# A change to a kernel

A Trainium2 kernel in raw Bass. Each change is traced through the code before it is run; then its result is given, and at the end why.

## The inputs

From the reference program:

~~~python
D_MODEL = 1024
BATCH = 1
SEQ = 256
DEPTH = 2
HEAD_DIM = 64
N_SB = 6
N_DSA = 6
N_IDX = 8
IDX_DIM = 64
TOPK_MAX = 256
N_HG = 4
HG_DK = 128
HG_DV = 64
D_FF = 4 * D_MODEL
ROPE_THETA = 500000.0
ROT_DIM = HEAD_DIM // 4
Q_BLOCK = 128
HG_CHUNK = 64
EPS = 1e-6
F_MIN = 1e-12
NEG = -1e30
W_SB = N_SB * HEAD_DIM
W_DSA = N_DSA * HEAD_DIM
W_HF = N_HG * HG_DK
W_HV = N_HG * HG_DV
IDX_SCALE = (IDX_DIM * N_IDX) ** -0.5
SPLITS = (W_SB, W_SB, W_SB,
          W_DSA, HEAD_DIM, HEAD_DIM,
          N_IDX * IDX_DIM, IDX_DIM, N_IDX,
          W_HF, W_HF, W_HV, W_HV,
          D_MODEL, D_MODEL, D_MODEL)
D_IN = sum(SPLITS)
N_MIXERS = 2
N_HY_LAYERS = (DEPTH + 1) // 2
N_AT_LAYERS = DEPTH // 2
D_MIX = D_MODEL
MEM_LEN = 256
MEM_HEADS = 4
D_MEM = MEM_HEADS * HEAD_DIM
D_MAIN = D_MIX - D_MEM
N_Q_HEADS = D_MAIN // HEAD_DIM
N_KV_HEADS = 4
GQA_GROUP = N_Q_HEADS // N_KV_HEADS
GRID_W = 64
ROPE_THETA_2 = 10000.0
ROPE_AXIS_DIM = HEAD_DIM // 2
HY_ORDER = 2
HY_SHORT = 3
def setup_inputs(seed=0):
    out = dict(first_inputs(seed))
    for name, value in second_inputs(seed + 1).items():
        if name != "x":
            out[name + "_2"] = value
    return out
def setup_inputs(seed=0):
    import zlib
    import numpy as np
    out = dict(_drawn_inputs(seed))
    spreads = {}
    factors = {'qn_dsa': 8.0,
     'kn_dsa': 8.0,
     'hgrn_lb': 3.936,
     'hgrn_onorm': 5.246,
     'ffn_norm_g_2': 3.47,
     'mem_norm_g_2': 8.0,
     'final_norm_g_2': 2.868,
     'hy_filt_b1_2': 5.543,
     'hy_filt_b2_2': 7.032,
     'hy_filt_freq_2': 8.0,
     'at_q_norm_g_2': 8.0,
     'at_k_norm_g_2': 8.0}
    for name, (base, spread) in spreads.items():
        noise = np.random.default_rng([zlib.crc32(name.encode()), seed]).standard_normal(out[name].shape)
        drawn = base * np.exp(spread * noise) if base else spread * noise
        out[name] = __import__('jax').numpy.asarray(drawn.astype(out[name].dtype))
    for name, factor in factors.items():
        out[name] = (out[name] * factor).astype(out[name].dtype)
    return out
~~~

## The kernel

This version passes the check below. Parts that the changes do not touch are left out, as marked.

~~~python
import math
from contextlib import ExitStack, contextmanager
import numpy as np
import concourse.bass as bass
from concourse import mybir
F32 = mybir.dt.float32
I32 = mybir.dt.int32
ALU = mybir.AluOpType
ACT = mybir.ActivationFunctionType
AX = mybir.AxisListType.X
P = 128
T = 256
NT = T // P
D = 1024
ND = D // P
DEPTH = 2
HD = 64
# ... lines 18 to 25 left out
ROT = HD // 4
# ... lines 27 to 38 left out
D_MAIN = 768
NM = D_MAIN // P
N_QH, N_KV, N_MEM = 12, 4, 4
N_EXP = 16
# ... lines 43 to 46 left out
ORD = 2
NC2 = ORD * D_MAIN
SLOTS = 6
MORE = 6
SLOT = 3072
TINY = -3.0e38
class Counter:
    def __init__(self, prog, name, start=0):
        self.prog, self.name, self.count = prog, name, start
        self.sem = prog.nc.alloc_semaphore(name)
        prog.counters.append(self)
    def mark(self):
        return Mark(self, self.count, self.prog.loop)
class Mark:
    def __init__(self, counter, count, loop):
        self.counter, self.count, self.loop = counter, count, loop
# ... lines 63 to 75 left out
        self.prog, self.eng, self.name = prog, eng, name
        self.sig = Counter(prog, "s_" + name)
# ... lines 78 to 91 left out
    def done(self, inst, counter=None):
        s = counter or self.sig
        inst.then_inc(s.sem, 1)
        s.count += 1
        return s.mark()
# ... lines 97 to 99 left out
class Program:
    def __init__(self, nc, per_iteration):
# ... lines 102 to 107 left out
        self.sp = Engine(self, nc.sync, "sp")
        self.engines = (self.pe, self.act, self.dve, self.pool)
        self.used = Counter(self, "used", SLOTS)
        nc.tensor.sem_inc(self.used.sem, SLOTS)
        self.landed = [Counter(self, f"landed{i}") for i in range(SLOTS + MORE)]
        self.ring = nc.alloc_sbuf_tensor("ring", [P, SLOTS, SLOT], F32)
# ... lines 114 to 118 left out
    def meet(self):
        marks = [e.sig.mark() for e in self.engines] + [self.used.mark()]
        for e in self.engines:
            e(*[m for m in marks if m.count])
        self.free_marks = [[] for _ in range(4)]
# ... lines 124 to 142 left out
    def dma(self, engine, name, pairs, *after):
        s = Counter(self, f"in_{name}")
        engine(*after)
        for to, of in pairs:
            engine.eng.dma_start(to, of).then_inc(s.sem, 16)
            s.count += 16
        return s.mark()
    def unit(self, src, rows, cols):
        slot = self.order.pop(0)
        self.order.append(slot)
        ring, at = slot
# ... lines 154 to 161 left out
    def grow(self, more):
        self.pe.eng.sem_inc(self.used.sem, MORE)
        self.used.count += MORE
        self.order += [(more, i) for i in range(MORE)]
# ... lines 166 to 168 left out
    def take(self):
        i = self.free_order.pop(0)
        self.pe(*self.free_marks[i])
        return i, self.psum[:, i, :, :]
    def give(self, i, *marks):
        self.free_marks[i] = list(marks)
        self.free_order.append(i)
class Kernel:
    def __init__(self, nc, per_iteration, ins, consts, out, probe=None):
        self.nc, self.ins, self.c, self.out = nc, ins, consts, out
        self.prog = Program(nc, per_iteration)
        p = self.prog
        self.PE, self.A, self.V, self.G = p.pe, p.act, p.dve, p.pool
        self.probes = probe
        self.room, self.names, self.fillers = ExitStack(), {}, []
    def probe(self, name, ap, *after):
        if self.probes is not None:
            o = self.nc.dram_tensor("dbg_" + name, tuple(ap.shape), F32, kind="ExternalOutput").ap()
            self.probes.append("dbg_" + name)
            m = self.prog.dma(self.G, "dbg_" + name, [(o, ap)], *after)
            self.G(m)
    def sb(self, name, shape, dt=F32):
        self.names[name] = self.names.get(name, 0) + 1
        name += f"_{self.names[name]}" if self.names[name] > 1 else ""
        return self.room.enter_context(self.nc.sbuf_tensor(name, shape, dt))
# ... lines 194 to 205 stand in the diff
        m = V.done(V.eng.tensor_scalar(out, ss, 1.0 / n, EPS, ALU.mult, ALU.add))
        A(m)
        m = A.done(A.eng.activation(out, out, ACT.Sqrt))
        V(m)
        return V.done(V.eng.reciprocal(out, out))
# ... lines 211 to 213 left out
    def normed_rows(self, x, xn, *after):
        V, A = self.V, self.A
        self.sqrt_table()
        V(*after)
        for tt in range(NT):
            A(*after[tt:tt + 1])
            m = A.done(A.eng.activation(xn[:, tt, :], x[:, tt, :], ACT.Square,
                                        accum_out=self.ss[:, tt:tt + 1]))
        m = self.rstd(self.ss[:, 0:NT], D, self.rs[:, 0:NT], m)
        A(m)
        V(m)
        for tt in range(NT):
            rs = self.rs[:, tt:tt + 1]
            mv = V.done(V.eng.tensor_scalar(xn[:, tt, 0:D // 2], x[:, tt, 0:D // 2], rs, None, ALU.mult))
            ma = A.done(A.eng.activation(xn[:, tt, D // 2:], x[:, tt, D // 2:], ACT.Copy, scale=rs))
        return mv, ma
    def turned(self, xn, xT, gain, *after):
        PE, A, V, p = self.PE, self.A, self.V, self.prog
# ... lines 232 to 255 left out
        for _ in range(n):
# ... lines 257 to 262 left out
    def project_T(self, src, xT, cols, evacuate):
        PE, p = self.PE, self.prog
        u = self.unit(src, ND, cols)
        n = cols // P
        i, ps = p.take()
        for c in range(n):
            o = ps[:, c // 2, (c % 2) * T:(c % 2) * T + T]
            for d in range(ND):
                if d == ND // 2:
                    PE(*self.xT_late)
                last = PE.eng.matmul(o, u[:, d, c * P:(c + 1) * P], xT[:, d, :],
                                     start=d == 0, stop=d == ND - 1)
        m = PE.done(last, p.used)
        flat = ps.rearrange("p a (b t) -> p (a b) t", t=T)[:, 0:n, :]
        p.give(i, *evacuate(n, flat, m))
    def project(self, src, xT, cols, evacuate):
        PE, p = self.PE, self.prog
        u = self.unit(src, ND, cols)
        i, ps = p.take()
# ... lines 282 to 289 left out
    def copy_to(self, dst, engine=None, scale=None):
        at = [0]
        def evacuate(n, ps, m):
            o = dst[:, at[0]:at[0] + n, :]
            at[0] += n
            return [self.copy(o, ps, m, engine, scale)]
        return evacuate
    def copy(self, o, i, m, engine=None, scale=None):
        engine = engine or self.A
        engine(m)
        if engine is self.A:
            r = engine.done(engine.eng.activation(o, i, ACT.Copy, scale=1.0 if scale is None else scale))
        elif scale is None:
            r = engine.done(engine.eng.tensor_copy(o, i))
        else:
            r = engine.done(engine.eng.tensor_scalar(o, i, scale, None, ALU.mult))
        self.m_copy = r
        return r
    def accumulate(self, srcs, lhsT, x, ready):
        PE, V, p = self.PE, self.V, self.prog
        PE(*ready(0))
        i, pa = p.take()
        j, pb = p.take()
        pair = (pa, pb)
        for n, (src, at, rows) in enumerate(srcs):
            PE(*(ready(n) if n else ()))
            u = self.unit(src, rows, D)
            end = n == len(srcs) - 1
            steps = [(r, tt) for r in range(rows) for tt in range(NT)]
            if end:
                steps.sort(key=lambda s: s[1])
            for r, tt in steps:
                for h in range(2):
                    last = PE.eng.matmul(pair[tt][:, h, :], lhsT[:, at + r, tt * P:(tt + 1) * P],
                                         u[:, r, h * 512:(h + 1) * 512],
                                         start=n == 0 and r == 0, stop=end and r == rows - 1)
                if end and (r, tt) == (rows - 1, 0):
                    m0 = PE.done(last)
            m1 = PE.done(last, p.used)
        marks = []
        for tt, m in ((0, m0), (1, m1)):
            V(m)
            marks.append(V.done(V.eng.tensor_tensor(x[:, tt, :], x[:, tt, :],
                                                    pair[tt].rearrange("p a b -> p (a b)"), ALU.add)))
        p.give(i, marks[0])
        p.give(j, marks[1])
        return marks
    def row_panels(self, w, n, first=0):
        out, at = [], first
        while at < n:
            r = min(3, n - at)
            out.append((w[at * P:(at + r) * P, :], at, r))
            at += r
        return out
    def setup(self):
        p, c, ins, sb = self.prog, self.c, self.ins, self.sb
        PE, A, V, G = self.PE, self.A, self.V, self.G
        self.ident = sb("ident", [P, P])
        self.x = sb("x", [P, NT, D])
        self.xT = sb("xT", [P, ND, T])
        self.xn = sb("xn", [P, NT, D])
# ... lines 351 to 354 left out
        m_x = p.dma(A, "x", [(self.x[:, :, :], ins["x"][0].rearrange("(a p) d -> p a d", p=P))])
        self.m_ident = p.dma(A, "ident", [(self.ident[:, :], c["ident"])])
        rows, at = [], 0
        self.col = {}
        for name in ("norm_mix", "norm_mlp", "hgrn_lb", "mix_norm_g_2", "ffn_norm_g_2", "mem_norm_g_2"):
            a = ins[name]
            n = math.prod(a.shape) // P
            flat = a.rearrange("a (b p) -> (a b) p", p=P) if len(a.shape) == 2 else a.rearrange("(b p) -> b p", p=P)
            rows.append((at, n, flat))
# ... lines 364 to 370 stand in the diff
        m = p.dma(p.sp, "rows", pairs)
        PE(m, self.m_ident)
        i, ps = p.take()
        PE.eng.transpose(ps[:, 0, 0:at], rowbuf[0:at, 0, :], self.ident[0:at, 0:at])
        m = PE.done(PE.eng.transpose(ps[:, 0, P:P + n_short], rowbuf[0:n_short, 1, :],
                                     self.ident[0:n_short, 0:n_short]))
        V(m)
        V.done(V.eng.tensor_copy(self.par[:, 0, 0:at], ps[:, 0, 0:at]))
        m_par = V.done(V.eng.tensor_copy(self.par[:, 1, 0:n_short], ps[:, 0, P:P + n_short]))
        p.give(i, m_par)
        self.m_par = m_par
        self.m_x = m_x
    def gains(self, name, l=0):
        at = self.col[name] + l * ND
        return self.par[:, 0, at:at + ND]
    def block1_memory(self):
        sb, p, c, A, G = self.sb, self.prog, self.c, self.A, self.G
        self.gate = sb("gate", [P, 4 * ND, T])
        self.mixT = sb("mixT", [P, ND, T])
# ... lines 390 to 397 left out
        self.work = sb("work", [P, NT, T])
        self.top8 = sb("top8", [P, NT, 8])
# ... lines 400 to 409 left out
        self.ones = sb("ones", [P, T])
# ... lines 411 to 420 left out
        V = self.V
# ... lines 422 to 432 left out
        at = self.col["hgrn_lb"]
# ... lines 434 to 454 left out
    def layer_vectors(self, l):
        p, V, G, ins = self.prog, self.V, self.G, self.ins
# ... lines 457 to 467 left out
    def held_back(self, t, *marks):
        G = self.G
# ... lines 470 to 472 left out
        PE, A, V, p = self.PE, self.A, self.V, self.prog
        PE(self.m_sqk)
        i, ps = p.take()
# ... lines 476 to 489 left out
        V.done(V.eng.scalar_tensor_tensor(out=e, in0=z, scalar=0.0, in1=e, op0=ALU.max, op1=ALU.add))
# ... lines 491 to 496 left out
    def sb_weights(self, c):
        PE, A, G = self.PE, self.A, self.G
        i, ps, e, m = self.sb_state[c]
# ... lines 500 to 516 left out
        PE, p = self.PE, self.prog
        e, m = self.sb_state[c]
        PE(m, self.m_sv)
        i, ps = p.take()
# ... lines 521 to 533 left out
    def branch(self, k, w, nrow, oT, after):
        PE, V, G, p = self.PE, self.V, self.G, self.prog
# ... lines 536 to 560 left out
    def dsa_rows(self):
        V, G = self.V, self.G
# ... lines 563 to 602 left out
    def dsa_turn(self):
        PE, p, d = self.PE, self.prog, self.dsa
# ... lines 605 to 613 left out
        for g in range(0, 9, 4):
# ... lines 615 to 621 left out
            flat = ps.rearrange("p a (b t) -> p (a b) t", t=T)
# ... lines 623 to 632 left out
    def dsa_index(self, tt):
        PE, A, V, G, p = self.PE, self.A, self.V, self.G, self.prog
# ... lines 635 to 637 left out
        hs = 4 if tt else 8
# ... lines 639 to 667 left out
    def dsa_select(self):
        V = self.V
# ... lines 670 to 674 left out
        for r in range(K_TOP // 8):
            src = self.score if r == 0 else self.work
            for tt in range(NT):
                if r:
                    V.eng.wait_ge(step, n_step - 1)
                V.eng.max(out=self.top8[:, tt, :], in_=src[:, tt, 0:(tt + 1) * P]).then_inc(step, 1)
# ... lines 681 to 697 left out
    def dsa_attend(self, tt):
        PE, A, V, p = self.PE, self.A, self.V, self.prog
# ... lines 700 to 702 left out
        slots = [0, 2, 1, 3, 4, 5] if tt else [0, 2, 4, 1, 3, 5]
# ... lines 704 to 735 left out
        for kt in range(tt + 1):
# ... lines 737 to 746 left out
        i, ps = p.take()
# ... lines 748 to 761 left out
        A, V = self.A, self.V
# ... lines 763 to 776 left out
    def hg_level(self, m_, w, free):
        A, V = self.A, self.V
        def halves(t):
# ... lines 780 to 794 left out
        PE, V, p = self.PE, self.V, self.prog
# ... lines 796 to 817 left out
    def hg_small(self):
        PE, V, p = self.PE, self.V, self.prog
        part = self.gatebuf
# ... lines 821 to 866 left out
        PE, A, V, p = self.PE, self.A, self.V, self.prog
        self.fill()
        PE(self.m_att, self.m_hvg)
        i, ps = p.take()
# ... lines 871 to 893 left out
        i, ps = p.take()
# ... lines 895 to 901 left out
    def mlp(self, l, ds):
        A, V, G, p, ins = self.A, self.V, self.G, self.prog, self.ins
        xn = self.normed_rows(self.x, self.xn, *self.m_xs)
        ready = self.turned(self.xn, self.xT, self.gcur[:, ND:], *xn)
        self.PE(*ready)
        hid, at = self.gate, [0]
        self.hid_marks = []
        def evacuate(n, ps, m):
            o = hid[:, at[0]:at[0] + n, :]
            at[0] += n
# ... lines 912 to 914 left out
            self.hid_marks.append(V.done(V.eng.tensor_tensor(o, o, o, ALU.mult)))
            return [m]
        w = ins["w_up"][ds(l, 1), :, :].rearrange("a d n -> (a d) n")
        for c in range(0, D_FF, 384):
            n = min(384, D_FF - c)
            self.project_T(w[:, c:c + n], self.xT, n, evacuate)
        w = ins["w_down"][ds(l, 1), :, :].rearrange("a d n -> (a d) n")
        self.m_xs = self.accumulate(self.row_panels(w, D_FF // P), hid, self.x,
                                    lambda n: [self.hid_marks[n]])
        self.sqrt_table()
    def block1(self):
        p, ins, A, V, PE = self.prog, self.ins, self.A, self.V, self.PE
        self.block1_memory()
# ... lines 928 to 934 stand in the diff
        self.topk_step = p.nc.alloc_semaphore("topk_step")
        with p.loop_of("layers", DEPTH) as l:
            self.sb_state, self.sb_free = {}, [None, None]
            self.hw_free = [None, None]
            self.m_sc = [None] * NT
            self.m_rel = self.m_lg = self.m_pt = None
            self.m_mix = {}
            xn = self.normed_rows(self.x, self.xn)
# ... lines 943 to 945 left out
            ready = self.turned(self.xn, self.xT, self.gcur[:, 0:ND], *xn)
            PE(*ready)
            w = ins["w_in"][ds(l, 1), :, :].rearrange("a d n -> (a d) n")
            xT = self.xT
            self.project_T(w[:, C_SQ:C_SQ + 384], xT, 384, self.copy_to(self.sqT, scale=HD ** -0.5))
            self.project_T(w[:, C_SK:C_SK + 384], xT, 384, self.copy_to(self.skT))
            self.m_sqk = self.m_copy
            def evac(dst):
                def f(ps, m):
                    self.m_ev = self.copy(dst, ps, m)
# ... lines 956 to 973 left out
            at = [0]
# ... lines 975 to 1020 left out
            self.fillers[4:4] = [
                lambda: self.project(w[:, C_HI:C_HI + 256], xT, 256, evac(self.hvg[:, :, 0:256])),
                lambda: self.project(w[:, C_HI + 256:C_HI + 512], xT, 256, silu_hg)]
# ... lines 1024 to 1034 left out
            b_hg = self.branch(2, br["w_br_hgrn"], 2, self.hg_oT, lambda: [m_hg])
            next(b_hg)
            next(b_hg)
            self.m_xs = self.accumulate(self.row_panels(br["w_out"], ND), self.mixT, self.x,
                                        lambda n: [self.m_mix[4 if n else 0]])
            self.mlp(l, ds)
# ... lines 1041 to 1052 stand in the diff
        pairs = [(self.router[:, i], ins["router_w_2"][i].rearrange("(c p) e -> p c e", p=P)) for i in range(DEPTH)]
        self.m_c2 = p.dma(G, "consts2", pairs + [(self.iota[:, :], c["iota"])])
        self.att_free = [None, None]
    def memory_units(self):
# ... lines 1057 to 1065 stand in the diff
        out, last_job = [], None
        for n, job in enumerate(jobs + [None]):
            k, was = n % 2, (n - 1) % 2
            if job:
                tt, qT, kT, v, oT = job
                i, ps = p.take()
# ... lines 1072 to 1081 left out
            if last_job:
# ... lines 1083 to 1086 left out
                for kt in range(NT):
# ... lines 1088 to 1092 left out
                mv = self.copy(pt[:, 1].rearrange("p h q -> p (h q)"), pt_ps[:, 1, :], m, V)
# ... lines 1094 to 1104 left out
            if last_job:
                PE(ma, mv)
                j, o_ps = p.take()
                for h in range(4):
                    o = slice((h % 2) * HD, (h % 2 + 1) * HD)
                    q = (h % 2) * 2 + h // 2
                    for kt in range(NT):
                        last = PE.eng.matmul(o_ps[o, h % 2, (h // 2) * P:(h // 2 + 1) * P], v1(kt, h), pt[:, kt, q, :],
                                             start=kt == 0, stop=kt == NT - 1)
                m = PE.done(last)
                out = []
                for b, e in ((0, A), (1, V)):
                    o = slice(b * HD, (b + 1) * HD)
                    out.append(self.copy(oT1[o, :, tt1 * P:(tt1 + 1) * P],
# ... lines 1119 to 1122 left out
    def attend(self, jobs):
        for out in self.attend_steps(jobs):
            pass
        return out
    def half(self, h):
# ... lines 1128 to 1135 stand in the diff
        big = 1.5 * 2.0 ** 23
        hi = 6.28125
        V(m)
        V.done(V.eng.tensor_scalar(h, ps, bias, freq, ALU.add, ALU.mult))
        V(V.last)
        V.done(V.eng.tensor_scalar(tmp, h, 1 / (2 * math.pi), big, ALU.mult, ALU.add))
        V(V.last)
        V.done(V.eng.tensor_scalar(tmp, tmp, big, None, ALU.subtract))
        for part in (hi, 2 * math.pi - hi):
            V(V.last)
            V.done(V.eng.scalar_tensor_tensor(out=h, in0=tmp, scalar=-part, in1=h, op0=ALU.mult, op1=ALU.add))
# ... lines 1147 to 1151 left out
    def hyena_filters(self):
        p, ins, c, sb = self.prog, self.ins, self.c, self.sb
        PE, A, V, G = self.PE, self.A, self.V, self.G
        with self.scope():
            featsT = sb("featsT", [N_FEAT, T])
            w1 = sb("w1", [N_FEAT, FILT])
# ... lines 1158 to 1165 stand in the diff
            ones = self.mainT[:, 7, 0:P]
            mem = sb("mem", [P, NT, D])
            n = NT * 2 * 384
            taps, mag = (self.flat(t)[:, 0:n].rearrange("p (a d n) -> p a d n", a=NT, d=2) for t in (self.xn, mem))
            rn = self.flat(self.mainT)[:, 0:384]
            skip = self.spec_i0[0:1, :]
# ... lines 1172 to 1178 stand in the diff
            m_ones = V.done(V.eng.memset(ones, 1.0))
            A(m_mem)
            V(m_mem)
            xn = self.normed_rows(mem, self.xn)
            A(*xn)
            PE(*self.turned(self.xn, self.xT, self.gains("mem_norm_g_2"), *xn))
# ... lines 1185 to 1193 left out
            PE(m_ones, self.m_dft)
            m_mag = m_taps = None
            m_filt = []
            for o in range(ORD):
                for q in range(2):
                    blk = slice(o * D_MAIN + q * 384, o * D_MAIN + (q + 1) * 384)
                    for tt in range(NT):
                        i, ps = p.take()
                        for d in range(2):
                            at = (2 * o + d) * D_MAIN + q * 384
# ... lines 1204 to 1263 left out
    def spectrum(self, z, zf, m):
        PE, A, V, p = self.PE, self.A, self.V, self.prog
        PE(*m)
        marks = []
        for fc in range(4):
# ... lines 1269 to 1276 left out
            marks.append(m)
        return marks
    def filtered(self, o, zf, pf, tmp, marks):
        V, G = self.V, self.G
        sp = self.spec
        V(*marks)
        G(*marks, V.last)
        for b in range(2):
            c = slice(b * 384, (b + 1) * 384)
            k = slice(o * D_MAIN + b * 384, o * D_MAIN + (b + 1) * 384)
            for f in range(2):
                mg = G.done(G.eng.tensor_tensor(tmp[:, f, c], zf[:, 2 + f, c], sp[:, 2 + f, k], ALU.mult))
            V.done(V.eng.tensor_tensor(pf[0][:, :, c], zf[:, 0:2, c], sp[:, 0:2, k], ALU.mult))
            V.done(V.eng.tensor_tensor(pf[1][:, :, c], zf[:, 0:2, c], sp[:, 2:4, k], ALU.mult))
            V(V.last, mg)
            V.done(V.eng.tensor_tensor(pf[0][:, :, c], pf[0][:, :, c], tmp[:, :, c], ALU.subtract))
            V(V.last)
            V.done(V.eng.tensor_tensor(tmp[:, 0, c], zf[:, 2, c], self.spec_i0[:, k], ALU.mult))
            V.done(V.eng.tensor_tensor(tmp[:, 1, c], zf[:, 3, c], sp[:, 1, k], ALU.mult))
            V(V.last)
            yield V.done(V.eng.tensor_tensor(pf[1][:, :, c], pf[1][:, :, c], tmp[:, :, c], ALU.add))
    def hyena(self):
# ... lines 1299 to 1313 stand in the diff
            PE(*self.turned(self.xn, self.xT, self.gains("mix_norm_g_2", 0), *self.m_xn))
            w = ins["hy_w_in_2"][0]
            sw = self.par[:, 1, :]
            uc_marks = {}
            def streams(c0):
                def f(n, ps, m):
                    m = self.copy(uT[:, c0:c0 + n, 1:T + 1], ps, m, A)
                    V(m)
                    for k in range(c0, c0 + n):
                        o = ucT[:, k, :]
                        V.done(V.eng.tensor_scalar(o, uT[:, k, 0:T], sw[:, k:k + 1], None, ALU.mult))
                    for j in (1, 2):
                        for k in range(c0, c0 + n):
                            V(V.last)
                            uc_marks[k] = V.done(V.eng.scalar_tensor_tensor(
                                out=ucT[:, k, :], in0=uT[:, k, j:j + T], scalar=sw[:, j * NU + k:j * NU + k + 1],
                                in1=ucT[:, k, :], op0=ALU.mult, op1=ALU.add))
# ... lines 1331 to 1333 left out
            for c0 in order:
                self.project_T(w[:, c0 * P:(c0 + 3) * P], self.xT, 384, streams(c0))
            chunks = list(range(NM)) + list(range(2 * NM, 3 * NM))
# ... lines 1337 to 1351 left out
            pf = [ucT[:, k:k + NM, :].rearrange("p a b -> p (a b)").rearrange("p (a b) -> p a b", a=2) for k in (0, 2 * NM)]
            z = xv[:, :, D_MAIN:]
            A(*uc_marks.values())
            halves = list(self.filtered(0, zf, pf, tmp, self.spectrum(z, zf, xv_marks)))
            self.project_T(w[:, NU * P:NU * P + 256], self.xT, 256, self.copy_to(self.cqT))
            PE(self.m_copy)
            xz = []
            for b in range(2):
                PE(halves[b])
                i, ps = p.take()
                for tt in range(NT):
                    for fc in range(4):
                        last = PE.eng.matmul(ps[:, tt, 0:384], self.idft[:, fc, tt * P:(tt + 1) * P],
                                             pf[fc // 2][:, fc % 2, b * 384:(b + 1) * 384], start=fc == 0, stop=fc == 3)
# ... lines 1366 to 1369 left out
                p.give(i, m)
                xz.append(m)
            cross = self.attend_steps(self.cross_jobs(0))
            next(cross)
            marks = self.spectrum(z, zf, xz)
# ... lines 1375 to 1408 stand in the diff
            tmp = sb("tmp3", [P, 4, 512])
            dup = sb("dup", [P, NT, N_KV, 2, HD])
            qT = sb("qT", [P, NM, T])
            kT = sb("kT", [P, N_KV, T])
            m_in = p.dma(G, "gqa", [
                (gain[:, 0, :], ins["at_q_norm_g_2"].broadcast_to((P, HD))),
                (gain[:, 1, :], ins["at_k_norm_g_2"].broadcast_to((P, HD))),
                (cs[:, :, :, :, :], self.c["axial"])])
            PE(*self.turned(self.xn, self.xT, self.gains("mix_norm_g_2", 1), *self.m_xn))
            w = ins["at_w_in_2"][0]
            V(m_in)
            def rows(c0, heads, k):
# ... lines 1421 to 1428 left out
                m = V.done(V.eng.tensor_reduce(ss.rearrange("p (t h) -> p t h", t=NT),
                                               sq.rearrange("p t (h e) -> p t h e", e=HD), AX, ALU.add))
# ... lines 1431 to 1439 left out
                half = heads * HD // 2
# ... lines 1441 to 1462 left out
            self.project_T(w[:, W:W + 256], self.xT, 256, self.copy_to(self.cqT))
            PE(self.m_copy)
            m_cross = self.attend(self.cross_jobs(1))
            PE(*marks)
            srcs = [lambda tt, c=c: qkv[:, tt, c * P:(c + 1) * P] for c in range(NM)]
            srcs += [lambda tt, c=c: dup[:, tt, c].rearrange("p a b -> p (a b)") for c in range(N_KV)]
            dst = [qT[:, c, :] for c in range(NM)] + [kT[:, c, :] for c in range(N_KV)]
            for g, n in ((0, 4), (4, 2), (6, 4)):
# ... lines 1471 to 1475 left out
                o = qT[:, g:g + n, :] if g < NM else kT[:, g - NM:g - NM + n, :]
                m = self.copy(o, ps.rearrange("p a (b t) -> p (a b) t", t=T)[:, 0:n, :], m)
                p.give(i, m)
            PE(m)
            per = N_QH // N_KV
            jobs = [(tt, lambda h, g=g: qT[self.half(h), 2 * g + h // 2, :],
                     lambda h, g=g: kT[self.half(h), (4 * g + h) // per, :],
# ... lines 1483 to 1515 stand in the diff
            for tt in range(NT):
                for d in range(ND):
                    if d == ND // 2:
                        PE(*self.xT_late)
                    last = PE.eng.matmul(ps[:, 0, tt * N_EXP:(tt + 1) * N_EXP], self.xT[:, d, tt * P:(tt + 1) * P],
                                         self.router[:, i, d, :], start=d == 0, stop=d == ND - 1)
# ... lines 1522 to 1525 left out
            lg = ps[:, 0, 0:NT * N_EXP].rearrange("p (a e) -> p a e", a=NT)
            V.done(V.eng.tensor_reduce(s[:, 0:NT], lg, AX, ALU.max))
            V(V.last)
            m = V.done(V.eng.tensor_tensor(af, lg, s[:, 0:NT].unsqueeze(2).broadcast_to((P, NT, N_EXP)), ALU.subtract))
# ... lines 1530 to 1533 left out
            V.done(V.eng.tensor_reduce(s[:, 4:4 + NT], af, AX, ALU.add))
# ... lines 1535 to 1537 left out
            m = V.done(V.eng.tensor_tensor(af, af, s[:, 4:4 + NT].unsqueeze(2).broadcast_to((P, NT, N_EXP)), ALU.mult))
            PE(m)
            k, ps = p.take()
            for tt in range(NT):
                last = PE.eng.transpose(ps[0:N_EXP, 0, tt * P:(tt + 1) * P], aff[:, tt, :], self.ident[:, :])
            m = PE.done(last)
            V(m)
            m = V.done(V.eng.tensor_copy(affT, ps[0:N_EXP, 0, 0:T]))
            p.give(k, m)
            for r in range(CAP // 8):
                src = affT if r == 0 else work
                V(V.last)
                V.done(V.eng.max(out=top8[:, :], in_=src))
                V(V.last)
                V.done(V.eng.match_replace(out=work, in_to_replace=top8[:, :], in_values=src, imm_value=TINY))
# ... lines 1553 to 1561 stand in the diff
                last = PE.eng.transpose(ps[:, 0, tt * N_EXP:(tt + 1) * N_EXP], slot[:, tt * P:(tt + 1) * P], self.ident[0:N_EXP, 0:N_EXP])
            m = PE.done(last)
            V(m)
            m = V.done(V.eng.tensor_copy(slots[:, :, :], ps[:, 0, 0:NT * N_EXP].rearrange("p (a e) -> p a e", a=NT)))
            p.give(k, m)
            V(m, self.m_c2)
            for tt in range(NT):
                pk = pick[:, tt].rearrange("p (e r) -> p e r", r=CAP)
                V.done(V.eng.tensor_tensor(pk, slots[:, tt, :].unsqueeze(2).broadcast_to((P, N_EXP, CAP)),
                                           self.iota[:, :].unsqueeze(1).broadcast_to((P, N_EXP, CAP)), ALU.is_equal))
            V(V.last)
            for tt in range(NT):
                pk, sh = (t[:, tt].rearrange("p (e r) -> p e r", r=CAP) for t in (pick, share))
                m = V.done(V.eng.tensor_tensor(sh, pk, aff[:, tt, :].unsqueeze(2).broadcast_to((P, N_EXP, CAP)), ALU.mult))
# ... lines 1576 to 1582 left out
            m = self.copy(shareT[:, :, :], ps.rearrange("p a (b t) -> p (a b) t", t=T), m)
# ... lines 1584 to 1589 left out
    def expert_group(self, i, g, ds, pick, pick_g, shareT, share_g, xgT, sig, hid, hidT, y, gain):
        p, ins = self.prog, self.ins
        PE, A, V = self.PE, self.A, self.V
# ... lines 1593 to 1595 left out
        k, ps = p.take()
# ... lines 1597 to 1611 left out
        ky, py = p.take()
# ... lines 1613 to 1634 left out
        def down(e):
# ... lines 1636 to 1646 left out
            for r0 in range(0, NM, 3):
                u = self.unit(w[r0 * P:(r0 + 3) * P, :], 3, D)
                for r in range(3):
                    j, c = (r0 + r) // 2, (r0 + r) % 2
                    for b in range(2):
                        last = PE.eng.matmul(py[32 * e:32 * e + 32, b, :], hidT[:, e % 2, c, 32 * j:32 * j + 32],
                                             u[:, r, b * 512:(b + 1) * 512], start=r0 + r == 0, stop=r0 + r == NM - 1)
                m = PE.done(last, p.used)
# ... lines 1655 to 1661 left out
        ma = self.copy(y[:, 0, :], py[:, 0, :], m, A)
        mv = self.copy(y[:, 1, :], py[:, 1, :], m, V)
        p.give(ky, ma, mv)
        PE(ma, mv)
        self.m_xs = []
        for tt in range(NT):
            k, ps = p.take()
            for b in range(2):
                last = PE.eng.matmul(ps[:, b, :], share_g[:, tt * P:(tt + 1) * P], y[:, b, :], start=True, stop=True)
            m = PE.done(last)
            V(m)
            m = V.done(V.eng.tensor_tensor(self.x[:, tt, :], self.x[:, tt, :], ps.rearrange("p a b -> p (a b)"), ALU.add))
            p.give(k, m)
# ... lines 1675 to 1684 stand in the diff
            g = self.sb("final_gain", [P, D])
            m = p.dma(self.G, "final", [(g[:, :], self.ins["final_norm_g_2"].unsqueeze(0).broadcast_to((P, D)))])
            V(m, *self.m_xn)
            stored = Counter(p, "stored")
            out = self.out[0].rearrange("(a p) d -> p a d", p=P)
            for tt in range(NT):
                m = V.done(V.eng.tensor_tensor(self.xn[:, tt, :], self.xn[:, tt, :], g[:, :], ALU.mult))
                self.prog.sp(m)
                self.nc.sync.dma_start(out[:, tt, :], self.xn[:, tt, :]).then_inc(stored.sem, 16)
                stored.count += 16
            self.prog.sp(stored.mark())
    def run(self):
        self.setup()
        with self.scope():
# ... lines 1699 to 1703 left out
def constants():
# ... lines 1705 to 1719 left out
    half = ROT // 2
# ... lines 1721 to 1751 left out
def build(new_bass, arrays):
    per_iteration = {}
    for _ in range(2):
        nc = new_bass()
        aps = {n: nc.dram_tensor(n, a.shape, F32, kind="ExternalInput").ap() for n, a in arrays.items()}
        ins = {n[3:]: a for n, a in aps.items() if n.startswith("in_")}
# ... lines 1758 to 1769 left out
~~~

## The check

Each version is built for the chip and then run in the instruction-level simulator with its race detector on. The run must end, and the outputs must be finite and agree with the reference within bounds. A version can fail by a data race, a semaphore race, a deadlock, NaN or inf, wrong values, a read of memory that it has not written, or a refusal by the build. The simulator fills memory that was never written with NaN and refuses most reads of bytes that still belong to an earlier tile.

## Change 1, to the kernel above

~~~diff
--- before.py
+++ after.py
@@ -194,12 +194,17 @@
     def flat(self, t):
         return t[:, :, :].rearrange("p a b -> p (a b)")
     @contextmanager
-    def scope(self):
+    def scope(self, meet=True):
         outer = self.room
         with ExitStack() as self.room:
             yield
-            self.prog.meet()
+            if meet:
+                self.prog.meet()
         self.room = outer
+    def grow_ring(self):
+        p = self.prog
+        p.pe(*[e.last for e in p.engines if e.sig.count])
+        p.grow(self.sb("more_ring", [P, MORE, SLOT]))
     def rstd(self, ss, n, out, after):
         V, A = self.V, self.A
         V(after)
@@ -364,7 +369,7 @@
             self.col[name] = at
             at += n
         n_short = 3 * 3 * NM
-        rowbuf = sb("rowbuf", [P, 2, P])
+        rowbuf = self.xn[:, 0, 0:2 * P].rearrange("p (a b) -> p a b", a=2)
         self.par = sb("par", [P, 2, P])
         pairs = [(rowbuf[a:a + n, 0, :], f) for a, n, f in rows]
         pairs.append((rowbuf[0:n_short, 1, :], ins["hy_short_w_2"][0].rearrange("a (b p) -> (a b) p", p=P)))
@@ -928,7 +933,7 @@
         self.gatebuf = self.big2[:, :, :]
         self.hg_oT = self.skT[:, 0:2, :]
         self.dsa_oT = self.sqT[:, :, :]
-        A(self.m_x)
+        A(self.m_x, self.m_par)
         V(self.m_x)
         p.sp(self.m_x)
         ds = bass.ds
@@ -1041,12 +1046,11 @@
     def block2_memory(self):
         sb, p, ins, c = self.sb, self.prog, self.ins, self.c
         G, V, PE = self.G, self.V, self.PE
-        self.mkT = sb("mkT", [P, DEPTH, 2, T])
-        self.mv = sb("mv", [P, DEPTH, NT, N_MEM * HD])
+        self.mkT, self.mv = [None, sb("mkT1", [P, 2, T])], [None, sb("mv1", [P, NT, N_MEM * HD])]
         self.router = sb("router", [P, DEPTH, ND, N_EXP])
         self.iota = sb("iota", [P, CAP])
         self.mainT = sb("mainT", [P, ND, T])
-        self.cqT = sb("cqT", [P, 2, T])
+        self.low = sb("low", [P, 3 * NM + 4, T])
         self.prob = self.flat(self.xn).rearrange("p (k h t) -> p k h t", k=2, h=4)
         self.probT = self.flat(self.xT).rearrange("p (k a h q) -> p k a h q", k=2, a=NT, h=4)
         self.st = sb("st", [P, 64])
@@ -1057,9 +1061,9 @@
         units = []
         for i in range(DEPTH):
             w = self.ins["w_mem_kv_2"][i]
-            units.append(lambda w=w, i=i: self.project_T(w[:, 0:256], self.xT, 256, self.copy_to(self.mkT[:, i])))
+            units.append(lambda w=w, i=i: self.project_T(w[:, 0:256], self.xT, 256, self.copy_to(self.mkT[i])))
             units.append(lambda w=w, i=i: self.project(w[:, 256:512], self.xT, 256,
-                                                       lambda ps, m: [self.copy(self.mv[:, i], ps, m)]))
+                                                       lambda ps, m: [self.copy(self.mv[i][:, :, :], ps, m)]))
         return units
     def attend_steps(self, jobs):
         PE, A, V, p, scale = self.PE, self.A, self.V, self.prog, HD ** -0.5
@@ -1128,8 +1132,8 @@
         return slice((h % 2) * HD, (h % 2 + 1) * HD)
     def cross_jobs(self, i):
         return [(tt, lambda h: self.cqT[self.half(h), h // 2, :],
-                 lambda h: self.mkT[self.half(h), i, h // 2, :],
-                 lambda kt, h: self.mv[:, i, kt, h * HD:(h + 1) * HD], self.mainT[:, NM:NM + 2, :])
+                 lambda h: self.mkT[i][self.half(h), h // 2, :],
+                 lambda kt, h: self.mv[i][:, kt, h * HD:(h + 1) * HD], self.mainT[:, NM:NM + 2, :])
                 for tt in range(NT)]
     def sine(self, ps, bias, freq, h, tmp, m):
         A, V = self.A, self.V
@@ -1158,8 +1162,9 @@
             w2 = sb("w2", [FILT, FILT])
             w3 = sb("w3", [FILT, 4 * D_MAIN])
             vec = sb("vec", [FILT, 3])
-            decay = sb("decay", [P, NT, D_MAIN])
-            hs = sb("hs", [P, NT, NC2])
+            streams = self.low[:, 0:3 * NM, :].rearrange("p a b -> p (a b)")
+            hs = streams[:, 0:NT * NC2].rearrange("p (a n) -> p a n", a=NT)
+            decay = streams[:, NT * NC2:].rearrange("p (a n) -> p a n", a=NT)
             hd = sb("hd", [P, NT, NC2])
             h1, h2 = self.cqT[0:FILT, 0, :], self.cqT[0:FILT, 1, :]
             tmp = self.mainT[0:FILT, 6, :]
@@ -1172,7 +1177,7 @@
             m_mem = p.dma(p.sp, "mem", [(mem[:, :, :], ins["mem_2"][0].rearrange("(a p) d -> p a d", p=P))], G.last)
             m = p.dma(p.sp, "filt", [
                 (featsT[:, :], c["featsT"]), (w1[:, :], ins["hy_filt_w1_2"][0]), (w2[:, :], ins["hy_filt_w2_2"][0]),
-                (w3[:, :], ins["hy_filt_w3_2"][0]), (decay[:, :, :], c["decay"]),
+                (w3[:, :], ins["hy_filt_w3_2"][0]), (decay, c["decay"]),
                 (skip, ins["hy_skip_2"].rearrange("a o c -> a (o c)"))]
                 + [(vec[:, k:k + 1], ins[n].rearrange("a f -> f a")) for k, n in
                    enumerate(("hy_filt_b1_2", "hy_filt_b2_2", "hy_filt_freq_2"))])
@@ -1299,15 +1304,16 @@
         p, ins, sb = self.prog, self.ins, self.sb
         PE, A, V, G = self.PE, self.A, self.V, self.G
         NU = 3 * NM
-        with self.scope():
+        ucT, self.idft = self.low[:, 0:NU, :], self.low[:, NU:NU + 4, :]
+        with self.scope(meet=False):
+            self.cqT = sb("cqT", [P, 2, T])
+            self.mkT[0], self.mv[0] = sb("mkT0", [P, 2, T]), sb("mv0", [P, NT, N_MEM * HD])
             self.dft = sb("dft", [P, NT, 2 * T])
-            self.idft = sb("idft", [P, 4, T])
             self.spec = sb("spec", [P, 4, NC2])
             self.spec_i0 = sb("spec_i0", [P, NC2])
             self.m_dft = p.dma(G, "dft", [(self.dft[:, :, :], self.c["dft"]), (self.idft[:, :, :], self.c["idft"])])
             self.hyena_filters()
             uT = sb("uT", [P, NU, T + 2])
-            ucT = sb("ucT", [P, NU, T])
             xv = sb("xv", [P, NT, 2 * D_MAIN])
             V.done(V.eng.memset(uT[:, :, 0:1], 0.0))
             V.done(V.eng.memset(uT[:, :, T + 1:T + 2], 0.0))
@@ -1375,34 +1381,37 @@
             next(cross)
             m_cross = next(cross)
             halves = list(self.filtered(1, zf, pf, tmp, marks))
-            def ready(n):
-                if n == 0:
-                    return m_cross
-                b = n - 1
-                PE(halves[b])
-                i, ps = p.take()
-                for q in range(3):
-                    for fc in range(4):
-                        last = PE.eng.matmul(ps[:, q // 2, (q % 2) * T:(q % 2) * T + T],
-                                             pf[fc // 2][:, fc % 2, (3 * b + q) * P:(3 * b + q + 1) * P],
-                                             self.idft[:, fc, :], start=fc == 0, stop=fc == 3)
-                m = PE.done(last)
-                V(m)
-                m = V.done(V.eng.tensor_tensor(self.mainT[:, 3 * b:3 * b + 3, :],
-                                               ps.rearrange("p a (b t) -> p (a b) t", t=T)[:, 0:3, :],
-                                               ucT[:, NM + 3 * b:NM + 3 * b + 3, :], ALU.mult))
-                p.give(i, m)
-                return [m]
-            w = ins["w_out_2"][0]
-            panels = self.row_panels(w, ND, NM) + self.row_panels(w, NM)
-            self.m_xs = self.accumulate(panels, self.mainT, self.x, ready)
-            self.m_xn = self.normed_rows(self.x, self.xn, *self.m_xs)
+        def ready(n):
+            if n == 0:
+                return m_cross
+            b = n - 1
+            PE(halves[b])
+            if b == 1:
+                self.grow_ring()
+            i, ps = p.take()
+            for q in range(3):
+                for fc in range(4):
+                    last = PE.eng.matmul(ps[:, q // 2, (q % 2) * T:(q % 2) * T + T],
+                                         pf[fc // 2][:, fc % 2, (3 * b + q) * P:(3 * b + q + 1) * P],
+                                         self.idft[:, fc, :], start=fc == 0, stop=fc == 3)
+            m = PE.done(last)
+            V(m)
+            m = V.done(V.eng.tensor_tensor(self.mainT[:, 3 * b:3 * b + 3, :],
+                                           ps.rearrange("p a (b t) -> p (a b) t", t=T)[:, 0:3, :],
+                                           ucT[:, NM + 3 * b:NM + 3 * b + 3, :], ALU.mult))
+            p.give(i, m)
+            return [m]
+        w = ins["w_out_2"][0]
+        panels = self.row_panels(w, ND, NM) + self.row_panels(w, NM)
+        self.m_xs = self.accumulate(panels, self.mainT, self.x, ready)
+        self.m_xn = self.normed_rows(self.x, self.xn, *self.m_xs)
     def gqa(self):
         p, ins, sb = self.prog, self.ins, self.sb
         PE, A, V, G = self.PE, self.A, self.V, self.G
         NH = N_QH + N_KV
         W = (NH + N_KV) * HD
-        with self.scope():
+        with self.scope(meet=False):
+            self.cqT = sb("cqT", [P, 2, T])
             qkv = sb("qkv", [P, NT, W])
             gain = sb("gain", [P, 2, HD])
             cs = sb("cs", [P, NT, 2, 2, 16])
@@ -1483,33 +1492,38 @@
                      lambda kt, h, g=g: qkv[:, kt, (NH + (4 * g + h) // per) * HD:(NH + (4 * g + h) // per + 1) * HD],
                      self.mainT[:, 2 * g:2 * g + 2, :]) for g in range(3) for tt in range(NT)]
             m = self.attend(jobs)
-            self.m_xs = self.accumulate(self.row_panels(ins["w_out_2"][1], ND), self.mainT, self.x, lambda n: m + m_cross)
-            self.m_xn = self.normed_rows(self.x, self.xn, *self.m_xs)
+        PE(*m, *m_cross)
+        self.grow_ring()
+        self.m_xs = self.accumulate(self.row_panels(ins["w_out_2"][1], ND), self.mainT, self.x, lambda n: [])
+        self.m_xn = self.normed_rows(self.x, self.xn, *self.m_xs)
     def experts(self, i):
         p, ins, sb = self.prog, self.ins, self.sb
         PE, A, V, G = self.PE, self.A, self.V, self.G
         NG = N_EXP // 4
+        self.prog.meet()
         with self.scope():
             aff = sb("aff", [P, NT, N_EXP])
-            affT, work = (self.cqT[0:N_EXP, k, :] for k in range(2))
-            main, xT = self.flat(self.mainT), self.flat(self.xT)
+            top8 = sb("top8b", [N_EXP, 8])
+            slots = sb("slots", [P, NT, N_EXP])
+            low, main, xT = (self.flat(t) for t in (self.low, self.mainT, self.xT))
+            at = [0]
+            def part(*shape):
+                n = math.prod(shape)
+                at[0] += n
+                v = low[:, at[0] - n:at[0]]
+                if len(shape) == 1:
+                    return v
+                names = "abc"[:len(shape)]
+                return v.rearrange(f"p ({' '.join(names)}) -> p {' '.join(names)}", **dict(zip(names[:-1], shape)))
+            affT, work, slot, ones = (part(T)[0:N_EXP, :] for _ in range(4))
+            pick_g, share_g = part(NT, P), part(T)
+            sig, hid, y, hidT = part(2, 256), part(2, 256), part(2, 512), part(2, 2, 96)
             W = N_EXP * CAP
             pick = main[:, 0:NT * W].rearrange("p (a w) -> p a w", a=NT)
             share = main[:, NT * W:2 * NT * W].rearrange("p (a w) -> p a w", a=NT)
             shareT = xT[:, 0:NG * T].rearrange("p (a t) -> p a t", a=NG)
             xgT = xT[:, NG * T:NG * T + ND * P].rearrange("p (a t) -> p a t", a=ND)
-            slot = sb("slot", [N_EXP, T])
-            ones = sb("ones3", [N_EXP, T])
-            top8 = sb("top8b", [N_EXP, 8])
-            slots = sb("slots", [P, NT, N_EXP])
-            pick_g = sb("pick_g", [P, NT, P])
-            share_g = sb("share_g", [P, T])
-            sig = sb("sig", [P, 2, 256])
-            hid = sb("hid", [P, 2, 256])
-            hidT = sb("hidT", [P, 2, 2, 96])
-            y = sb("y", [P, 2, 512])
-            p.grow(sb("more_ring", [P, MORE, SLOT]))
-            m_ones = V.done(V.eng.memset(ones[:, :], 1.0))
+            m_ones = V.done(V.eng.memset(ones, 1.0))
             gain = self.gains("ffn_norm_g_2", i)
             PE(*self.turned(self.xn, self.xT, gain, *self.m_xn), self.m_c2)
             k, ps = p.take()
@@ -1553,9 +1567,9 @@
             V(V.last)
             V.done(V.eng.tensor_scalar(work, work, 2 * NEG, None, ALU.is_lt))
             V(V.last, m_ones)
-            V.done(V.eng.tensor_tensor_scan(slot[:, :], ones[:, :], work, 0.0, ALU.mult, ALU.add))
+            V.done(V.eng.tensor_tensor_scan(slot, ones, work, 0.0, ALU.mult, ALU.add))
             V(V.last)
-            m = V.done(V.eng.tensor_tensor(slot[:, :], slot[:, :], work, ALU.mult))
+            m = V.done(V.eng.tensor_tensor(slot, slot, work, ALU.mult))
             PE(m)
             k, ps = p.take()
             for tt in range(NT):
@@ -1675,10 +1689,10 @@
             self.m_xs.append(m)
     def block2(self):
         self.block2_memory()
-        self.hyena()
-        self.experts(0)
-        self.gqa()
-        self.experts(1)
+        for i, mixer in enumerate((self.hyena, self.gqa)):
+            with self.scope():
+                mixer()
+                self.experts(i)
     def finish(self):
         p, V, A = self.prog, self.V, self.A
         with self.scope():
~~~

### Trace

1. Hunks in order.
- `scope(meet=True)`: the closing `meet()` becomes optional. `grow_ring` is new: PE waits on each engine's `last`, then `p.grow` takes `more_ring` [P, 6, 3072].
- `rowbuf` becomes a view of `xn[:, 0, 0:256]`; block 1 adds `A(self.m_x, self.m_par)`.
- `mkT`, `mv` split per layer; `cqT` moves into the mixer scopes; `low` [P, 22, 256] is new.
- Filters: `hs`, `decay` move into `low`. `ucT`, `idft` are also in `low`.
- `hyena` and `gqa`: inner scope without a meet; output projection outside it; ring grown before the experts.
- `experts`: `meet()` first, temporaries carved from `low`, no own `grow`.
- `block2`: outer scope around mixer and experts.

2. `rowbuf`. The DMA fills rows of `xn`; two transposes read them on PE; V's copies give `m_par`, after the second transpose signals. The first later writer of `xn` is A's Square in `normed_rows`. A is ordered after `m_par`, and V writes its half only after A's result through `rstd`. The width is 2*128 = 256 elements, inside 1024. Closed.

3. `low` during the filters. `hs` takes 2*1536 = 3072 elements and `decay` 2*768 = 1536; together 4608 = 18*256, exactly `0:3*NM`. `idft` is 18:22, so its DMA is disjoint. `ucT` overwrites `hs` and `decay` after `hyena_filters`, whose `with self.scope()` still meets at its end. No overlap remains.

4. `low` in `experts`. Parts: 4*256 = 1024, `pick_g` 256, `share_g` 256, `sig` 512, `hid` 512, `y` 1024, `hidT` 384, total 3968 of 5632. `affT`, `work`, `slot`, `ones` all start at partition 0, with 16 rows. `ones` is memset before the scan and `V(V.last, m_ones)` guards it. Earlier `ucT` and `idft` readers finish before `self.prog.meet()`. Closed.

5. Split memory tensors. `self.copy_to(self.mkT[i])` slices [P, 2, T] in three dimensions; `self.mv[i][:, :, :]` matches the copied PSUM shape. `mkT[0]` and `mv[0]` are assigned before `hyena_filters`, and `mkT[1]`, `mv[1]` outlive both mixers. `cqT` exists in the first scope before `h1`, `h2`, and a new one before gqa's `copy_to(self.cqT)`. Names and indices hold.

6. Space with the larger ring, bytes per partition: two rings 147456; `ident` 512; `x`, `xT`, `xn` 24576; `par` 1024; `mkT1` and `mv1` 4096; `router` 1024; `iota` 128 (CAP 32, since four experts fill P); `mainT` 8192; `low` 22528; `st` 256. The sum is 209792. `aff`, `top8b`, `slots` add 288: 210080 of about 212992. Small tensors on left-out lines must fit in about 2,700; nothing printed contradicts that. For hyena, `idft`, `ucT`, `hs` and `decay` now sit in `low`, so its peak does not grow relative to the previous arrangement. No refusal is shown.

7. Does `more_ring` reuse the inner hyena scope's bytes safely? The inner ExitStack has closed, and `self.sb` in `ready(2)` uses the outer room. Old occupants are read by PE, A, V and G. `grow_ring` waits on every engine's last signal: V's includes all of `halves`, PE's includes cross attention and the last spectrum. The remaining PE panel matmuls read `mainT` and the old ring, not those bytes. The memory handover itself closes.

8. Does the same wait order the `used` increments? `done` reads `s = counter or self.sig`, and panels end with `m1 = PE.done(last, p.used)`, which counts `used` and not `s_pe`. The definition of `last` is left out; its use beside `e.sig.count` indicates the mark of `sig`, and `done` stores no other mark. `meet` lists `self.used.mark()` separately, consistent with that.

9. Run `accumulate` for hyena. Panels are (at 6, 2 rows), (0, 3 rows), (3, 3 rows). n=0: PE waits `m_cross`, matmuls, `used` +1. n=1: `ready(1)` does the inverse transform, signals PE `sig`, V multiplies, and PE waits for V; then 3*2*2 = 12 matmuls, `used` +1. n=2: `PE(halves[1])`, already due, then `grow_ring`. PE's `last` is the inverse transform of `ready(1)`, before the 12 matmuls. V's `last` is its multiply, already awaited. So no wait covers panel n=1.

10. Next comes `self.pe.eng.sem_inc(self.used.sem, MORE)`. The Trainium skill's PSUM page separates sequencer semaphore operations from engine instructions: the sequencer waits only for earlier ones to be dispatched. Hence +6 can land before panel n=1's completion increment.

11. Numbers: let U units be issued through n=1. With U's release pending, `used` is 6+U-1 = U+5; full release gives U+6. The early growth gives U+11. The wait lines in `unit` are left out, but six initial credits imply that unit U+6, reusing unit U's slot, needs U+6. That wait should be met by U's matmul completion; the growth's increments can meet it instead. Units U+2 onward come from the experts' stream, and SP can prefetch them. Slot U could then be overwritten while the 12 matmuls read it.

12. Previously `grow` followed the preceding scope's `meet()`, which waited on `self.used.mark()`. That protection is gone for hyena. For gqa, the last `used` increment is from `cqT`; later PE transposes and attention matmuls signal `sig`, and matmuls complete in program order, so PE's `last` covers it. Only hyena is exposed.

13. PSUM: `accumulate` holds two of four slots and `ready` takes a third, then gives it back with V's mark. `experts` meets before use. The trimming of `order` after growth is on left-out lines.

14. Weighing: the arrangement of `low` and the memory reuse holds. The fault found is two increments of `used`, a PE completion and a PE sequencer increment, unordered before a credit wait. The overwritten ring slot would be its consequence, so the semaphore race ranks ahead of the data race. Uncertainty lies in the hidden `last` and `unit` lines. The forecast is a semaphore race at the hyena growth.

Verdict before the run: it fails with a semaphore race (chance of passing: 35 in 100).

### Result

The version failed with a data race.

~~~text
RaceCondition: Single-core race (core 0)
WRITE(low) without proper synchronization with prior op WRITE(gate) which is DVE instruction #484, but this WRITE is only synchronized with DVE instructions through #480. The current op is SDMA packets on HWDGE queue of SP (qSPDynamicHW) engines 0,1,2,3,4,5,6,7,8,9,10,11,12,13,14,15 (#108 on engine 0).
Prior Instruction I-2910 : DVE TensorTensor wait:S[s_act]>=R[DVE_tmp_2907] out=[dt.float32@gate_set+6144:[[8192, 128], [1, 768]]] in=[dt.float32@gate_set+6144:[[8192, 128], [1, 768]], dt.float32@gate_set+6144:[[8192, 128], [1, 768]]] op=AluOpType.mult  update:S[s_dve]++1
Current Instruction I-3307 :  SP DMACopy out=[dt.float32@low_set+3072:[[5632, 128], [1, 1536]]] in=[dt.float32@const_decay_set:[[1536, 128], [1, 1536]]] queue=qSPDynamicHW mode=Copy oob_is_err=True cce_op=AluOpType.bypass single_packet=False ant_dge_precooked=True  update:S[in_filt]+=16
~~~

## Trying a fix

The current line is the SP load of `decay`: 1536 elements at `low`+3072 = NT*NC2. The prior line is `mlp` squaring `hid` chunks 24 to 26 of `gate`: offset 24*256 = 6144, 768 elements. The headline says that the load is ordered after DVE only through #480, not #484. `meet` makes PE, A, V and G wait, but not SP; the `mem` load, just before `filt`, waits only for `G.last`, and Pool's later `meet` wait adds no signal. Moving `decay` into `low` set this off, as `low` likely reuses `gate` bytes. SP must wait for every engine's current signal before `mem`; that order covers `filt` too, without stalling SP at each `meet`. `grow_ring` has a similar incomplete wait: its `last` marks likely omit `used`, as step 9 found; its wait is completed too.

~~~diff
--- before.py
+++ after.py
@@ -204,5 +204,5 @@
     def grow_ring(self):
         p = self.prog
-        p.pe(*[e.last for e in p.engines if e.sig.count])
+        p.pe(*[e.last for e in p.engines if e.sig.count], p.used.mark())
         p.grow(self.sb("more_ring", [P, MORE, SLOT]))
     def rstd(self, ss, n, out, after):
@@ -1175,5 +1175,6 @@
             rn = self.flat(self.mainT)[:, 0:384]
             skip = self.spec_i0[0:1, :]
-            m_mem = p.dma(p.sp, "mem", [(mem[:, :, :], ins["mem_2"][0].rearrange("(a p) d -> p a d", p=P))], G.last)
+            m_mem = p.dma(p.sp, "mem", [(mem[:, :, :], ins["mem_2"][0].rearrange("(a p) d -> p a d", p=P))],
+                          *[e.sig.mark() for e in p.engines])
             m = p.dma(p.sp, "filt", [
                 (featsT[:, :], c["featsT"]), (w1[:, :], ins["hy_filt_w1_2"][0]), (w2[:, :], ins["hy_filt_w2_2"][0]),
~~~

SP now waits for V's count after the last block 1 addition, so #484 precedes both loads, and that addition waited for the final matmuls that read `gate`. All awaited work uses ring loads issued earlier, so no waiting cycle appears. PE's wait on `used` counts only its earlier completions and the starting credits. No space is added. The hidden handling of marks and ring order, and faults after the first stop, remain the risk. Chance of passing: 77 in 100.

The patched version passed the check.

The run confirms that the named race is gone; the patched version was not run on a chip. The `mem` hunk cures it, giving up overlap of SP's two loads with block 1's tail. "SP must wait for every engine's current signal" asks for more than the named pair needs: V's mark alone would put `decay` after the squares of `hid` and the matmuls that read them. The `grow_ring` hunk, resting on a guess at `last`, was not tested alone. "only its earlier completions and the starting credits" is false at gqa's growth: `self.used.count += MORE` counted hyena's growth too.

## Why change 1 failed

A write to reused bytes must be ordered after their last accesses; for the load of `decay`, by waits that reach the queue that issues it. In the passing kernel `decay` was allocated after `spec`, past the 32768 bytes of `gate` if both scopes share a base, so the address likely protected it. The Trainium skill's page "Trainium Architecture — The Big Picture" calls unsynchronised concurrent access to the same memory a real hazard: on a chip `decay` could replace `hid` values before PE reads them (not run).

The trace in hindsight. Step 3 went wrong: "No overlap remains". It compared `hs`, `decay`, `ucT` and `idft` only with each other, and never asked what block 1 kept there or which engine writes `decay`. If both scopes start at the same base, likely but not printed, `mkT1`, `mv1`, `router`, `iota` and `mainT` take 13440 bytes, so `decay` covers 25728 to 31872, inside the 32768 bytes of `gate`.

Step 14 repeats the error of step 3 when it says that the arrangement of `low` holds.

The recounted sums 209792 and 288 in step 6 hold. Steps 8 to 12 predicted a race on `used` at `grow_ring`. The failing run does not show it, and that place comes later than the filter load. The patched version adds `p.used.mark()` to PE's wait there, which orders the growth after the earlier panel release, so it does not have that suspected fault. Whether the checker would have reported it was not run.

To carry over. When a buffer moves to a new address, find the earlier occupants of those bytes and check that each new write, a DMA's included, is ordered after their last accesses, directly or through other waits. A barrier orders only the engines that wait in it and whatever waits for a signal that they give after it.
